# A change to a kernel

A Trainium2 kernel in Tile. Each change is traced through the code before it is run; then its result is given, and at the end why.

## The inputs

From the reference program:

~~~python
D_MODEL = 2048
BATCH = 1
SEQ = 256
DEPTH = 2
DEC_BATCH = 8
DEC_SEQ = 4
PAST_LEN = 1024
PAGE_SIZE = 128
N_A_LAYERS = DEPTH // 2
N_B_LAYERS = DEPTH - N_A_LAYERS
HGRN_EXPAND = 128
HGRN_HEADS = D_MODEL // HGRN_EXPAND
HGRN_DK = HGRN_EXPAND
HGRN_DV = D_MODEL // HGRN_HEADS
HGRN_WIDTH = HGRN_HEADS * HGRN_DK
HGRN_CHUNK = 16
ATTN_HEAD_DIM = 64
ATTN_Q_HEADS = D_MODEL // ATTN_HEAD_DIM
ATTN_KV_HEADS = max(1, ATTN_Q_HEADS // 8)
ATTN_GROUP = ATTN_Q_HEADS // ATTN_KV_HEADS
WINDOW = 128
ROT_DIM = ATTN_HEAD_DIM // 4
ROPE_THETA = 500000.0
D_FF = int(math.ceil(8 * D_MODEL / 3 / 256)) * 256
RMS_EPS = 1e-6
kernel_name = "yoco_hgrn2_swa_sink_decode_step"
_drawn_inputs = setup_inputs
def setup_inputs(seed: int = 0) -> dict:
    key = jax.random.key(seed)
    ks = jax.random.split(key, 24)
    f32 = jnp.float32
    def w(k, shape, fan_in):
        return jax.random.normal(k, shape, f32) * (fan_in ** -0.5)
    def gain(k, shape):
        return 1.0 + 0.02 * jax.random.normal(k, shape, f32)
    w_buf = min(WINDOW, PAST_LEN)
    return {
        "x_prompt": jax.random.normal(ks[0], (BATCH, SEQ, D_MODEL), f32),
        "x_sample": jax.random.normal(ks[1], (DEC_BATCH, DEC_SEQ, D_MODEL), f32),
        "state_hgrn": jax.random.normal(ks[2], (N_A_LAYERS, DEC_BATCH, HGRN_HEADS, HGRN_DK, HGRN_DV), f32),
        "cache_k_win": jax.random.normal(ks[3], (DEC_BATCH, w_buf, ATTN_KV_HEADS, ATTN_HEAD_DIM), f32),
        "cache_v_win": jax.random.normal(ks[4], (DEC_BATCH, w_buf, ATTN_KV_HEADS, ATTN_HEAD_DIM), f32),
        "norm_mix_pre": gain(ks[5], (DEPTH, D_MODEL)),
        "norm_mix_post": gain(ks[6], (DEPTH, D_MODEL)),
        "norm_ffn_pre": gain(ks[7], (DEPTH, D_MODEL)),
        "norm_ffn_post": gain(ks[8], (DEPTH, D_MODEL)),
        "hgrn_w_in": w(ks[9], (N_A_LAYERS, D_MODEL, 4 * HGRN_WIDTH), D_MODEL),
        "hgrn_lower_bounds": jax.random.normal(ks[10], (N_A_LAYERS + 1, HGRN_WIDTH), f32),
        "hgrn_g_norm": gain(ks[11], (N_A_LAYERS, HGRN_HEADS * HGRN_DV)),
        "hgrn_w_out": w(ks[12], (N_A_LAYERS, HGRN_WIDTH, D_MODEL), HGRN_WIDTH),
        "kv_norm": gain(ks[13], (D_MODEL,)),
        "w_kv": w(ks[14], (D_MODEL, 2 * ATTN_KV_HEADS * ATTN_HEAD_DIM), D_MODEL),
        "attn_w_q": w(ks[15], (N_B_LAYERS, D_MODEL, ATTN_Q_HEADS * ATTN_HEAD_DIM), D_MODEL),
        "attn_sinks": 0.5 * jax.random.normal(ks[16], (N_B_LAYERS, ATTN_Q_HEADS), f32),
        "attn_w_out": w(ks[17], (N_B_LAYERS, ATTN_Q_HEADS * ATTN_HEAD_DIM, D_MODEL), ATTN_Q_HEADS * ATTN_HEAD_DIM),
        "ffn_w_gate_up": w(ks[18], (DEPTH, D_MODEL, 2 * D_FF), D_MODEL),
        "ffn_w_down": w(ks[19], (DEPTH, D_FF, D_MODEL), D_FF),
    }
def setup_inputs(seed=0):
    import zlib
    import numpy as np
    out = dict(_drawn_inputs(seed))
    spreads = {}
    factors = {'norm_ffn_post': 3.258,
     'hgrn_g_norm': 2.737,
     'kv_norm': 20.877,
     'attn_sinks': 14.122,
     'cache_k_win': 8.0,
     'cache_v_win': 8.0}
    for name, (base, spread) in spreads.items():
        noise = np.random.default_rng([zlib.crc32(name.encode()), seed]).standard_normal(out[name].shape)
        drawn = base * np.exp(spread * noise) if base else spread * noise
        out[name] = __import__('jax').numpy.asarray(drawn.astype(out[name].dtype))
    for name, factor in factors.items():
        out[name] = (out[name] * factor).astype(out[name].dtype)
    return out
~~~

## The kernel

This version passes the check below. Parts that the changes do not touch are left out, as marked.

~~~python
from collections import deque
from contextlib import ExitStack
import numpy as np
import concourse.bass as bass
import concourse.bacc as bacc
import concourse.tile as tile
from concourse import mybir
from concourse.bass_utils import run_bass_kernel_spmd
F32 = mybir.dt.float32
F32R = mybir.dt.float32r
BF16 = mybir.dt.bfloat16
U8 = mybir.dt.uint8
AF = mybir.ActivationFunctionType
ALU = mybir.AluOpType
P = 128
D = 2048
KT = D // P
TP = 256
NB = 8
TS = 32
NT = TP + TS
H = 16
DFF = 5632
NF = DFF // P
HD = 64
NPAIR = 2
WIN = 128
PAST = 1024
EPS = 1e-6
NEG = -1.0e30
ROT = 16
THETA = 500000.0
LEVELS = (1, 2, 4, 8, 16, 32, 64)
ORDER = np.concatenate([np.arange(P), np.arange(TP - 1, P - 1, -1)])
NL = len(LEVELS)
LOW = 5
KQ = 4 * P + 2 * TS
NMASK = LOW * TS + (NL - LOW) * P + P + 2 * TS
FFN_PARTS = (16, 16, 12)
PROJ_BANKS = 5
LEAD = 4
LOOK = 4
ND1, W1, ND2, W2 = 12, 2, 24, 3
XDELAY = 16
REC_DELAY = 2
SPACE = 3
WORK = 10
SQ = 2
CUT_A, CUT_B = 8, 8
PACE = 1
STEADY = 3
TL = 4
LAG = 1
RDEL, RPER, HDEL = 0, 2, 2
H2, H3, SLOAD = 13, 9, 5
W0 = 0
QB, OB = 1, 2
VB0, VBN = 4, 2
NDV, TURN = 2, 2
DEC0, DECN = 5, 4
L0, PD0, PP0 = 2, 1, 2
PRE0, PRE1 = 2, 4
VIA_PE = (0, 1, 2, 3)
PTB, YA, YB = 1, 2, 2
SPLIT, SPLIT0 = 2, 1
GD, GP = 5, 2
BL = 2
WARM = 30
WARM0 = 8
EARLY = 2
TAIL = 2
MANUAL = {mybir.EngineType.PE, mybir.EngineType.Activation}
G_MIX_PRE, G_MIX_POST, G_FFN_PRE, G_FFN_POST = 0, 32, 64, 96
G_KV, G_GN, G_LB = 128, 144, 160
NG = 192
def weight_plan(I):
    plan = []
    for hd in range(H):
        plan += [I["w_in"][hd, c] for c in range(KT // 2)]
    def out(name, cuts):
        for k0, n in cuts:
            for mg in range(4):
                plan.extend(I[name][mg, k0 // 2 + c] for c in range(n // 2))
    def ffn(l):
        base = 0
        for n in FFN_PARTS:
            for g in range(n // 2):
                plan.extend(I["w_gu"][l, base // 2 + g, c] for c in range(KT // 2))
            for mg in range(4):
                plan.extend(I["w_dn"][l, mg, base // 2 + c] for c in range(n // 2))
            base += n
    def queries(qg):
        plan.extend(I["w_q"][qg, c] for c in range(KT // 2))
    out("w_oh", ((0, CUT_A), (CUT_A, KT - CUT_A)))
# ... lines 95 to 103 left out
def trunk(tc, I, O):
    nc = tc.nc
    ctx = ExitStack()
    const = ctx.enter_context(tc.tile_pool(name="const", bufs=1))
    xa = ctx.enter_context(tc.tile_pool(name="xa", bufs=4))
    wr = ctx.enter_context(tc.tile_pool(name="wr", bufs=3))
    wh = ctx.enter_context(tc.tile_pool(name="wh", bufs=LEAD + 1))
    wl = ctx.enter_context(tc.tile_pool(name="wl", bufs=LEAD + 1))
    sc = ctx.enter_context(tc.tile_pool(name="sc", bufs=2))
    pp = ctx.enter_context(tc.tile_pool(name="pp", bufs=PROJ_BANKS, space=bass.MemoryType.PSUM))
    pm = ctx.enter_context(tc.tile_pool(name="pm", bufs=8 - PROJ_BANKS, space=bass.MemoryType.PSUM))
    ctx.enter_context(tc.manual_schedule(engines=MANUAL))
    def mm(out, lhsT, rhs, start, stop):
        nc.tensor.matmul(out, lhsT, rhs, start=start, stop=stop, skip_group_check=True)
    def strided(t, start, dims):
        return bass.AP(t.tensor, t.offset + start, [t.ap[0], *dims])
    def small():
        return pm.tile([P, 512], F32, tag="pm", name="pm")
    def warm(n, rhs):
        ps = small()
        for _ in range(n):
            mm(ps[:, :rhs.shape[-1]], rhs[:, :P], rhs, True, True)
    def work(name):
        return sc.tile([P, NT], F32, tag="w", name=name, bufs=WORK)
    both = const.tile([P, NG + KT * NT], F32, name="both")
    gains, h = both[:, :NG], both[:, NG:].rearrange("p (k n) -> p k n", k=KT)
    def load_x(queue, k0, k1):
        a, b = NG * (k0 > 0) + NT * k0, NG + NT * k1
        queue.dma_start(both[:, a:b], I["x"][:, a:b])
    load_x(nc.scalar, 0, 1)
    load_x(nc.scalar, 1, 2)
    early = sc.tile([P, P], BF16, tag="nms", name="early", bufs=1)
    nc.vector.memset(early, 1.0)
    ident = const.tile([P, P], F32, name="ident")
    ones = const.tile([P, P], F32, name="ones")
    nc.vector.memset(ones, 1.0)
    epsb = const.tile([P, 1], F32, name="epsb")
    nc.vector.memset(epsb, EPS)
    tasks = []
    clock = [0]
    def launch(gen, delay=0, period=1, late=False):
        task = [clock[0] + 1 + delay, period, gen, late]
        tasks.append(task)
        return task
    def step(task):
        try:
            next(task[2])
            task[0] = clock[0] + task[1]
        except StopIteration:
            tasks.remove(task)
    def tick():
        clock[0] += 1
        for task in sorted(tasks, key=lambda t: t[3]):
            if task in tasks and task[0] <= clock[0]:
                step(task)
    def finish(task):
        while task in tasks:
            step(task)
    def drain():
        while tasks:
            tick()
# ... lines 165 to 169 left out
    def split_next():
        n = count[0]
        raw = borrowed[n] if n < EARLY else wr.tile([P, 2, 512], F32, tag="raw", name="raw")
        hi = wh.tile([P, 2, 512], F32R, tag="hi", name="hi")
        lo = wl.tile([P, 2, 512], F32R, tag="lo", name="lo")
        flat = [z.rearrange("p a b -> p (a b)") for z in (raw, hi, lo)]
        cuts = ((0, 256, 512, 1024), (0, 512, 1024))[n] if n < EARLY else (0, 1024)
        pieces = [[z[:, c0:c1] for z in flat] for c0, c1 in zip(cuts, cuts[1:])]
        for (c0, c1), (r, _, _) in zip(zip(cuts, cuts[1:]), pieces):
# ... lines 179 to 184 left out
    def next_weights(lead):
        lead = min(lead, 1 + count[1] // 2)
        while count[0] < min(len(plan), count[1] + 1 + lead):
            while lows and len(lows) > LAG - 1:
                lows.popleft()()
            split_next()
        while lows and len(ready) - len(lows) < 1 + (lead > LAG):
            lows.popleft()()
        count[1] += 1
        return ready.popleft()
    def project(nk, xs, done, prep=None, each=None, lead=STEADY, look=LOOK):
        accs = [pp.tile([P, 512], F32, tag="acc", name="acc")[:, :NT] for _ in range(4)]
        ahead = 0
        tail = TAIL if each is not None else 0
        def passes(kt, ms, hi, lo):
            xh, xl = xs(kt)
            ws = [[w[:, kt % 2, m * P:(m + 1) * P] for w in (hi, lo)] for m in ms]
            for m, (w1, w2) in zip(ms, ws):
                mm(accs[m], w1, xh, kt == 0, False)
                if count[1] > EARLY:
                    mm(accs[m], w2, xh, False, False)
            for m, (w1, w2) in zip(ms, ws):
                mm(accs[m], w1, xl, False, kt == nk - 1)
            if count[1] <= EARLY:
                for m, (w1, w2) in zip(ms, ws):
                    mm(accs[m], w2, xh, False, False)
# ... lines 211 to 233 left out
    def unload(accs):
        out = []
        for a in accs:
            t = work("un")
            nc.scalar.copy(t, a)
            out.append(t)
        return out
    def operand():
        return xa.tile([P, 8, 2, NT], F32R, tag="xa", name="xa")
    def mix_tile():
        return operand().bitcast(F32).rearrange("p a b n -> p (a b) n")
    def picker(tiles, base=0):
        return lambda kt: (tiles[(base + kt) // 8][:, (base + kt) % 8, 0, :], tiles[(base + kt) // 8][:, (base + kt) % 8, 1, :])
    def make_x(tiles, kt, gcol):
        xh, xl = picker(tiles)(kt)
        g = gains[:, gcol + kt:gcol + kt + 1]
        nc.scalar.activation(xh, h[:, kt, :], AF.Identity, scale=g)
        def low():
            nc.vector.scalar_tensor_tensor(xl, h[:, kt, :], g, xh.bitcast(F32), op0=ALU.mult, op1=ALU.subtract)
        return low
    def root_tables():
        nc.scalar.preload_act_table_set("natural_log_exp_and_others")
    def rsqrt_mean(out, y0, ms, totals, n):
        cuts = parts(len(totals))
        for c, total in zip(cuts, totals):
            nc.scalar.activation(y0[:, c], total, AF.Ln, bias=epsb, scale=1.0 / n)
        for c in cuts:
            nc.scalar.activation(y0[:, c], y0[:, c], AF.Exp, scale=-0.5)
        for c, total in zip(cuts, totals):
            nc.vector.tensor_scalar(ms[:, c], total, -0.5 / n, -0.5 * EPS, op0=ALU.mult, op1=ALU.add)
        for _ in range(2):
            for c in cuts:
                nc.vector.tensor_mul(ms[:, c], ms[:, c], y0[:, c])
        for c in cuts:
            nc.vector.scalar_tensor_tensor(out[:, c], ms[:, c], 1.5, y0[:, c], op0=ALU.add, op1=ALU.mult)
    def parts(n):
        return [slice(NT // n * z, NT // n * (z + 1)) for z in range(n)]
    class Norm:
        def __init__(self, name):
            self.r = sc.tile([P, NT], F32, tag=name, name=name, bufs=1)
            self.ss = sc.tile([P, 2, NT], F32, tag="ss", name="ss", bufs=1)
            self.n = 0
            self.ps = None
            self.kept = None
        def square(self, src):
            if self.n == 0:
                nc.scalar.activation(self.ss, src, AF.Square)
                self.n = 1
                return lambda: None
            sq = sc.tile([P, 2, NT], F32, tag="sq", name="sq", bufs=SQ)
            nc.scalar.activation(sq, src, AF.Square)
            return lambda: nc.vector.tensor_add(self.ss, self.ss, sq)
        def square_one(self, src):
            sq = sc.tile([P, 2, NT], F32, tag="sq", name="sq", bufs=SQ)
            nc.scalar.activation(sq[:, 0, :], src, AF.Square)
            return lambda: nc.vector.tensor_add(self.ss[:, 0, :], self.ss[:, 0, :], sq[:, 0, :])
        def keep(self, src):
            self.kept = sc.tile([P, 2, NT], F32, tag="sq", name="sq", bufs=SQ)
            nc.scalar.activation(self.kept[:, 0, :], src, AF.Square)
        def fold(self):
            nc.vector.tensor_add(self.ss[:, 0, :], self.ss[:, 0, :], self.ss[:, 1, :])
        def flush(self, n=1):
            self.ps = [small()[:, :NT // n] for _ in range(n)]
            for c, ps in zip(parts(n), self.ps):
                mm(ps, ones, self.ss[:, 0, c], True, False)
            for c, ps in zip(parts(n), self.ps):
                if self.kept is not None:
                    mm(ps, ones, self.kept[:, 0, c], False, False)
        def tail(self, src):
            sq = sc.tile([P, 2, NT], F32, tag="sq", name="sq", bufs=SQ)
            for c, ps in zip(parts(len(self.ps)), self.ps):
                nc.scalar.activation(sq[:, 0, c], src[:, c], AF.Square)
                mm(ps, ones, sq[:, 0, c], False, True)
        def finish(self):
            ms = sc.tile([P, NT], F32, tag="nms", name="nms", bufs=1)
            y0 = sc.tile([P, NT], F32, tag="ny0", name="ny0", bufs=1)
            rsqrt_mean(self.r, y0, ms, self.ps, D)
    def pre_norm(wait, delay=0, pace=None):
        norm = Norm("rpre")
# ... lines 313 to 330 left out
        return norm.r, launch(run(), delay=delay), pending
    def gain(mix, gcol, kt):
        nc.scalar.activation(mix[:, kt, :], mix[:, kt, :], AF.Identity, scale=gains[:, gcol + kt:gcol + kt + 1])
    def post_norm(mix, norm, gcol, then):
        norm.finish()
        for kt in range(13, KT):
            gain(mix, gcol, kt)
        xlows = deque()
        def prep(kt):
            if kt == 0:
                for k in range(2):
                    for c in parts(SPLIT0 if k == 0 else 1):
                        nc.vector.tensor_mul(mix[:, k, c], mix[:, k, c], norm.r[:, c])
                    for c in parts(SPLIT0 if k == 0 else 1):
                        nc.vector.tensor_add(h[:, k, c], h[:, k, c], mix[:, k, c])
            elif kt % 2 == 0:
                two, hh = mix[:, kt:kt + 2, :], h[:, kt:kt + 2, :]
                nc.vector.tensor_mul(two, two, norm.r.unsqueeze(1).broadcast_to([P, 2, NT]))
                xlows.popleft()()
                nc.vector.tensor_add(hh, hh, two)
                xlows.popleft()()
            xlows.append(then(kt))
            if kt == KT - 1:
                while xlows:
                    xlows.popleft()()
        return prep
    def partial(pick, n, mix, first, norm=None, gcol=None, fill=None):
        add = None
        def each(m, acc):
            nonlocal add
            dst = mix[:, 12 + m, :]
            if add is not None:
                add()
                add = None
            for c in parts(1 if m < 3 else SPLIT):
                nc.vector.tensor_add(dst[:, c], acc[:, c], dst[:, c])
            if m < 2:
                add = norm.square_one(dst)
                if m == 0:
                    gain(mix, gcol, 12)
            elif m == 2:
                norm.keep(dst)
            else:
                norm.flush(SPLIT)
                if fill is not None:
                    fill(PRE0)
                norm.tail(dst)
                if fill is not None:
                    fill(PRE1)
                else:
                    warm(WARM, pick(0)[0])
        for mg in range(4):
            def done(accs):
                dsts = [mix[:, 4 * mg + m, :] for m in range(4)]
                for m in range(4):
                    if first:
                        nc.scalar.copy(dsts[m], accs[m])
                    else:
                        nc.vector.tensor_add(dsts[m], accs[m], dsts[m])
                if norm is not None:
                    def squares(k):
                        one, two = norm.square(mix[:, k:k + 2, :]), norm.square(mix[:, k + 2:k + 4, :])
                        yield
                        one()
                        two()
                        for kt in range(k, k + 4):
                            gain(mix, gcol, kt)
                            if kt % 2:
                                yield
                        if k == 8:
                            norm.fold()
                    launch(squares(4 * mg))
            project(n, pick, done, each=each if norm is not None and mg == 3 else None)
    def ffn(x, r, rtask, pending, mix, prep, gcol, fill=None):
        def gate(accs, pick, g, free=False):
            t1s, t2s = [], []
            for a in range(2):
# ... lines 408 to 414 left out
            def rest():
                for a in range(2):
                    nc.vector.tensor_mul(t2s[a], t2s[a], t1s[a])
                    nc.scalar.copy(pick(2 * g + a)[0], t2s[a])
                yield
                for a in range(2):
                    ah, al = pick(2 * g + a)
                    nc.vector.tensor_sub(al, t2s[a], ah.bitcast(F32))
            launch(rest())
        norm = Norm("rpost")
# ... lines 425 to 429 left out
                    def done(accs):
                        raw = unload(accs)
                        pending.append(lambda: gate(raw, pick, 0))
                    project(KT, picker(x), done, prep, lead=BL)
                else:
                    def done(accs):
                        finish(rtask)
                        gate(accs, pick, g)
# ... lines 438 to 443 left out
    def out_proj(o, mix, cut, gcol):
        norm = Norm("rpost")
        partial(picker(o), cut, mix, True)
        drain()
        partial(picker(o, cut), KT - cut, mix, False, norm, gcol)
        return norm
    root_tables()
    ps = small()
    for _ in range(WARM0):
        mm(ps.rearrange("p (a b) -> p a b", a=4), early, early.unsqueeze(1).broadcast_to([P, 4, P]), True, True)
    x = [operand(), operand()]
    lb = const.tile([P, 3, H], F32, name="lb")
# ... lines 456 to 469 left out
    def lower_bound():
        b0, b1 = gains[:, G_LB:G_LB + H], gains[:, G_LB + H:G_LB + 2 * H]
        nc.vector.tensor_max(lb[:, 0, :], b0, b1)
        nc.vector.tensor_sub(lb[:, 1, :], b0, lb[:, 0, :])
        nc.vector.tensor_sub(lb[:, 2, :], b1, lb[:, 0, :])
        yield
        nc.scalar.activation(lb[:, 1:3, :], lb[:, 1:3, :], AF.Exp)
        yield
        nc.vector.tensor_add(lb[:, 0, :], lb[:, 1, :], lb[:, 2, :])
        nc.vector.reciprocal(lb[:, 0, :], lb[:, 0, :])
        nc.vector.tensor_mul(lb[:, 0, :], lb[:, 1, :], lb[:, 0, :])
        nc.vector.tensor_scalar(lb[:, 1, :], lb[:, 0, :], -1.0, 1.0, op0=ALU.mult, op1=ALU.add)
    with tc.tile_pool(name="hg", bufs=2) as hg:
        borrowed.extend(hg.tile([P, 2, 512], F32, tag=tag, name="raw", bufs=1) for tag in ("s0", "vb"))
        split_next()
        lmask = hg.tile([P, LOW, TS], U8, name="lmask", bufs=1)
        wmask = hg.tile([P, NL - LOW, P], U8, name="wmask", bufs=1)
        qmask = hg.tile([TS, 2, TS // 2], U8, name="qmask", bufs=1)
        imask = hg.tile([TS, TS], U8, name="imask", bufs=1)
        eyes = hg.tile([P, 2, TS], F32, name="eyes", bufs=1)
        second = hg.tile([P, P], U8, name="second", bufs=1)
        bmask = hg.tile([P, NB + 4], F32, name="bmask", bufs=1)
        scp = hg.tile([P, 2 * P], F32, name="scp", bufs=1)
        scs = hg.tile([P, TS], F32, name="scs", bufs=1)
        nc.gpsimd.memset(scs, 0.0)
        vs = hg.tile([P, P], F32, name="vs", bufs=1)
        nc.gpsimd.memset(vs, 0.0)
        def constants():
            wide = hg.tile([P, NMASK], mybir.dt.int32, tag="vb", name="wide", bufs=1)
# ... lines 499 to 511 left out
        ones_r = hg.tile([P, P], F32R, name="ones_r", bufs=1)
# ... lines 513 to 516 left out
        def gate_norm(items):
            y0 = hg.tile([P, 2, NT], F32, tag="y0", name="y0", bufs=1)
            yh = hg.tile([P, 2, NT], F32R, tag="yh", name="yh", bufs=1)
            yl = hg.tile([P, 2, NT], F32R, tag="ms", name="yl", bufs=1)
# ... lines 521 to 526 left out
            sums = [small() for _ in range(2)]
            for j, ps in enumerate(sums):
                mm(ps[:, :NT], ones_r, yh[:, j, :], True, False)
                mm(ps[:, :NT], ones_r, yl[:, j, :], False, True)
            ms = hg.tile([P, 2, NT], F32, tag="ms", name="ms", bufs=1)
            for j, ps in enumerate(sums):
                nc.scalar.activation(y0[:, j, :], ps[:, :NT], AF.Ln, bias=epsb, scale=1.0 / P)
                nc.vector.tensor_scalar(ms[:, j, :], ps[:, :NT], -0.5 / P, -0.5 * EPS, op0=ALU.mult, op1=ALU.add)
            nc.scalar.activation(y0, y0, AF.Exp, scale=-0.5)
            yield
            nc.vector.tensor_mul(ms, ms, y0)
            nc.vector.tensor_mul(ms, ms, y0)
            yield
            nc.vector.scalar_tensor_tensor(y0, ms, 1.5, y0, op0=ALU.add, op1=ALU.mult)
            yield
            for j, (hd, o_sb, gs) in enumerate(items):
                nc.vector.scalar_tensor_tensor(o_sb, o_sb, gains[:, G_GN + hd:G_GN + hd + 1], y0[:, j, :], op0=ALU.mult, op1=ALU.mult)
                nc.vector.tensor_mul(o_sb, o_sb, gs)
                nc.scalar.copy(o_pick(hd)[0], o_sb)
# ... lines 546 to 549 left out
        def evacuate(hd, accs, r):
            fg = hg.tile([P, NT], F32, tag="fg", name="fg", bufs=QB)
            kq = hg.tile([P, KQ], F32, tag="kq", name="kq", bufs=QB)
            gs = hg.tile([P, NT], F32, tag="gs", name="gs", bufs=3)
# ... lines 554 to 565 left out
        def recurrence(hd, delay, q, fg, kq, v, gs):
            ks, qs, q1 = kq[:, 4 * P:4 * P + TS], kq[:, 4 * P + TS:], kq[:, P:2 * P]
            s0 = hg.tile([P, NB, P], F32, tag="s0", name="s0", bufs=1)
            (nc.gpsimd if hd else nc.sync).dma_start(s0, I["s0"][hd])
            rv = hg.tile([P, 3, TS], F32, tag="rep", name="rep", bufs=QB)
# ... lines 571 to 578 left out
            tt = hg.tile([P, NT], F32, tag="tt", name="tt", bufs=QB)
            Ts = [fg]
            toff = 0
            def pair():
                nonlocal toff
                B = LEVELS[len(Ts) - 1]
                nb = (NT if B < 4 else TP) // (2 * B)
                Tv = Ts[-1][:, :2 * nb].rearrange("p (j two) -> p j two", two=2)
                Tn = tt[:, toff:toff + nb]
                toff += nb
                nc.vector.tensor_mul(Tn, Tv[:, :, 0], Tv[:, :, 1])
                Ts.append(Tn)
            def decay(*bs):
                t4 = Ts[2][:, TP // 4:NT // 4]
                for b in bs:
                    nc.scalar.activation(s0[:, b, :], s0[:, b, :], AF.Identity, scale=t4[:, b:b + 1])
            kms, qms = [], []
            def halves(li):
                B = LEVELS[li]
                return strided(kq, 0, [(2 * P + B, 2), (2 * B, P // B), (1, B)])
            def queries(li):
                B = LEVELS[li]
                return strided(kq, P, [(P + B, 2), (2 * B, P // (2 * B)), (1, B)])
            def merge(li):
                B = LEVELS[li]
                km = hg.tile([P, P], F32, tag="km", name="km", bufs=LOW + 1)
                nc.scalar.copy(km.rearrange("p (j s b) -> p j s b", s=2, b=B), strided(kq, 0, [(2 * B, P // (2 * B)), (3 * P + B, 2), (1, B)]))
                kms.append(km)
                if li < LOW:
                    qm = hg.tile([P, P], F32, tag="qm", name="qm", bufs=LOW)
                    nc.scalar.copy(qm.rearrange("p (s j b) -> p s j b", s=2, b=B), queries(li))
                    qms.append(qm)
            def scale(li):
                B = LEVELS[li]
                nc.vector.tensor_mul(halves(li), halves(li), strided(Ts[li], 1, [(-1, 2), (2, P // B), (0, B)]))
            few = hg.tile([P, 2, 2, TS], F32, tag="few", name="few", bufs=1)
            def sample_scale(li):
                B = LEVELS[li]
                n = TS // (2 * B)
                nc.scalar.copy(few[:, li].rearrange("p a c -> p (a c)"), kq[:, 4 * P:])
                kv = strided(kq, 4 * P, [(TS + B, 2), (2 * B, n), (1, B)])
                nc.vector.tensor_mul(kv, kv, strided(Ts[li], TP // B + 1, [(-1, 2), (2, n), (0, B)]))
            def wide_scores(li):
                B = LEVELS[li]
                n = P // (2 * B)
                ps = small()
                mm(ps[:, :P].rearrange("p (s j b) -> p s j b", s=2, b=B), kms.pop(0), queries(li), True, True)
                scale(li)
                def put():
                    nc.vector.copy_predicated(strided(scp, P, [(B - P, 2), (2 * B, n), (1, B)]),
                                              wmask[:, li - LOW].rearrange("p (s j b) -> p s j b", s=2, b=B),
                                              ps[:, :P].rearrange("p (s j b) -> p s j b", s=2, b=B))
                return put
            merge(0)
            yield
            pair()
            scale(0)
            sample_scale(0)
            merge(1)
# ... lines 638 to 648 left out
            rk = hg.tile([P, 3, TS], F32, tag="rep", name="rep", bufs=QB)
# ... lines 650 to 653 left out
            vt = hg.tile([P, 2, P], F32, tag="vt", name="vt", bufs=1)
            v3 = hg.tile([3 * TS, P], F32R, tag="v3", name="v3", bufs=1)
# ... lines 656 to 660 left out
            vb = hg.tile([3 * TS, NB, P], F32R, tag="vb", name="vb", bufs=1)
            def spread(b0, b1):
                nc.vector.tensor_tensor(vb[:, b0:b1], v3.bitcast(F32).unsqueeze(1).broadcast_to([3 * TS, b1 - b0, P]),
                                        bmask[:3 * TS, b0:b1].unsqueeze(2).broadcast_to([3 * TS, b1 - b0, P]), op=ALU.mult)
# ... lines 665 to 674 left out
            k3 = hg.tile([3 * TS, P], F32R, tag="k3", name="k3", bufs=1)
            nc.scalar.copy(k3, k3ps[:3 * TS, :P])
            nc.vector.tensor_sub(k3[2 * TS:3 * TS], k3ps[2 * TS:3 * TS, :P], k3[2 * TS:3 * TS].bitcast(F32))
            yield
            pair()
            ps, past = small(), small()
            for t in range(2):
                for g in range(4):
                    a = t * P + g * TS
                    mm(ps[TS * g:TS * (g + 1), t * TS:(t + 1) * TS], k0[:, a:a + TS], q[:, a:a + TS], True, True)
            for li in range(LOW):
                km, qm = kms.pop(0), qms.pop(0)
                for g in range(4):
                    a = slice(TS * g, TS * (g + 1))
                    mm(ps[a, (2 + li) * TS:(3 + li) * TS].rearrange("p (s c) -> p s c", s=2), km[:, a], strided(qm, TS * g // 2, [(P // 2, 2), (1, TS // 2)]), True, True)
            z = (2 + LOW) * TS
            mm(ps[:TS, z:z + TS], few[:, 0, 0, :], q[:, TP:NT], True, True)
            for li, B in ((0, 1), (1, 2)):
                mm(ps[:TS, z + TS + 16 * li:z + TS + 16 * li + 16].rearrange("p (j b) -> p j b", b=B), few[:, li, 0, :],
                   few[:, li, 1, :].rearrange("p (j two b) -> p j two b", two=2, b=B)[:, :, 1, :], True, True)
            for g in range(4):
                mm(past[TS * g:TS * (g + 1), :2 * P].rearrange("p (b c) -> p b c", b=2), qs, s0[:, 2 * g:2 * g + 2, :], True, True)
            cs = hg.tile([P, 2, TS], F32, tag="cs", name="cs", bufs=1)
            nc.vector.tensor_mul(cs, ps[:, :2 * TS].rearrange("p (t c) -> p t c", t=2), eyes)
            for li in range(LOW):
                B = LEVELS[li]
# ... lines 701 to 709 left out
            every = hg.tile([P, P], F32, tag="every", name="every", bufs=1)
            nc.scalar.copy(every, past[:, :P])
            nc.vector.copy_predicated(every, second, past[:, P:2 * P])
            yield
            pair()
            put = wide_scores(LOW)
            merge(NL - 1)
            nc.vector.tensor_tensor(scp.rearrange("p (t g c) -> p t g c", t=2, g=4), cs.unsqueeze(2).broadcast_to([P, 2, 4, TS]),
                                    bmask[:, NB:].unsqueeze(1).unsqueeze(3).broadcast_to([P, 2, 4, TS]), op=ALU.mult)
            spread(0, NB // 2)
            decay(*range(NB // 2))
            yield
            put()
            put = wide_scores(NL - 1)
            spread(NB // 2, NB)
            decay(*range(NB // 2, NB))
            def state(half):
                ps = small()
                mm(ps.rearrange("p (b c) -> p b c", b=4), k3, vb[:, 4 * half:4 * half + 4, :], True, True)
                sh = s0[:, 4 * half:4 * half + 4, :].rearrange("p b c -> p (b c)")
                nc.vector.tensor_add(sh, ps, sh)
            yield
            put()
            state(0)
            ps = small()
            for t in range(2):
                nc.tensor.transpose(ps[:, t * P:(t + 1) * P], kq[:, 3 * P * t:3 * P * t + P], ident)
            ktk = hg.tile([P, 2, P], F32, tag="ktk", name="ktk", bufs=1)
            nc.scalar.copy(ktk.rearrange("p a b -> p (a b)"), ps[:, :2 * P])
# ... lines 739 to 741 left out
            smid = hg.tile([P, P], F32, tag="smid", name="smid", bufs=1)
# ... lines 743 to 752 left out
            o_sb = hg.tile([P, NT], F32, tag="o", name="o", bufs=OB)
# ... lines 754 to 771 left out
            def begin(hd, accs, delay):
                nonlocal task
                if task is not None:
                    finish(task)
                vals = evacuate(hd, accs, r)
                task = launch(recurrence(hd, delay, *vals))
            def done(accs):
                if hd == 0:
                    raw = unload(accs)
                    pending.append(lambda: begin(0, raw, REC_DELAY))
                else:
                    finish(rtask)
                    begin(hd, accs, REC_DELAY)
            project(KT, picker(x), done, first_x if hd == 0 else None, look=L0 if hd == 0 else LOOK)
        mix = mix_tile()
        norm = out_proj(o_op, mix, CUT_A, G_MIX_POST)
# ... lines 788 to 790 left out
    with tc.tile_pool(name="mixa", bufs=1) as mp:
        mix = mp.tile([P, KT, NT], F32, name="mix")
        norm = ffn(x, r, rtask, pending, mix, prep, G_FFN_POST)
# ... lines 794 to 797 left out
        def make_xkv():
            low = None
            for kt in range(KT):
                nxt = make_x(xkv, kt, G_KV)
                if low is not None:
                    low()
                low = nxt
                yield
            low()
        xtask = launch(make_xkv(), delay=XDELAY)
        raw = [None] * 4
        def done(accs):
            raw[0] = unload(accs)
        project(KT, picker(x), done, prep, lead=BL)
    with tc.tile_pool(name="at", bufs=2) as at:
        tab = at.tile([P, 2, NT], F32, name="tab", bufs=1)
        nc.gpsimd.dma_start(tab, I["rope"])
        pmask = at.tile([P, P], F32, name="pmask", bufs=1)
        nc.gpsimd.dma_start(pmask, I["pmask"])
        newer = at.tile([P, P], U8, name="newer", bufs=1)
        wide = at.tile([P, P], mybir.dt.int32, tag="kc", name="wide", bufs=1)
        nc.gpsimd.dma_start(wide, I["newer"])
        def narrow():
            nc.vector.tensor_copy(newer, wide)
            yield
        launch(narrow(), delay=6)
        older = at.tile([P, P], F32, name="older", bufs=1)
        nc.gpsimd.dma_start(older, I["older"])
        smask = at.tile([P, 192], F32, name="smask", bufs=1)
        nc.gpsimd.dma_start(smask, I["smask"])
        sink_p = at.tile([P, NPAIR, 8, 2], F32, name="sink_p", bufs=1)
        nc.gpsimd.dma_start(sink_p, I["sink_p"])
        sink_s = at.tile([P, NPAIR, 2], F32, name="sink_s", bufs=1)
        nc.gpsimd.dma_start(sink_s, I["sink_s"])
        perm = [(i + 8) % 16 if i < 16 else i for i in range(32)]
        kk = at.tile([P, NPAIR, P + NT], F32, name="kk", bufs=1)
        vtok = at.tile([P, 3, 4 * HD], F32, name="vtok", bufs=1)
        vnew = at.tile([P, 4 * HD], F32, name="vnew", bufs=1)
        pnew = at.tile([P, 2, 2 * P], F32, name="pnew", bufs=1)
        nc.gpsimd.memset(vnew, 0.0)
        nc.gpsimd.memset(pnew, 0.0)
        qs = [at.tile([P, NB, 8, 4], F32, tag="qs", name="qs") for _ in range(NPAIR)]
        def rotate(acc, scale):
            t1, t2 = work("t1"), work("t2")
            nc.vector.stream_shuffle(t2, acc, perm)
            nc.vector.scalar_tensor_tensor(t1, acc, scale, tab[:, 0, :], op0=ALU.mult, op1=ALU.mult)
            def rest():
                nc.vector.scalar_tensor_tensor(t2, t2, scale, tab[:, 1, :], op0=ALU.mult, op1=ALU.mult)
                return t1, t2
            return rest
        def evacuate_kv(accs):
            rest = [rotate(accs[a], 1.0) for a in range(2)]
            vv = []
            back = at.tile([P, 2, P], F32, tag="kc", name="back", bufs=1)
# ... lines 852 to 863 left out
            def turn():
                for _ in range(TURN):
                    yield
                for a in range(2):
                    v = vv[a]
                    ps = small()
                    for t, tile in enumerate((v[:, :P], back[:, a, :], v[:, P:TP])):
                        nc.tensor.transpose(ps[:, t * P:(t + 1) * P], tile, ident)
                    nc.tensor.transpose(ps[:TS, 3 * P:], v[:, TP:NT], ident)
                    nc.scalar.copy(vtok[:, :, a * P:(a + 1) * P], ps[:, :3 * P].rearrange("p (a b) -> p a b", a=3))
                    nc.scalar.copy(vnew[:TS, a * P:(a + 1) * P], ps[:TS, 3 * P:])
            launch(turn())
        def evacuate_q(qgs):
            for qg in qgs:
                pair = qg // 2
                for m in range(4):
                    j = 4 * (qg % 2) + m
                    t1, t2 = rotate(raw[qg][m], HD ** -0.5)()
                    q = at.tile([P, TP], F32, tag="q", name="q", bufs=8)
                    nc.vector.tensor_add(q, t1[:, :TP], t2[:, :TP])
                    nc.vector.tensor_add(qs[pair][:, :, j, :], t1[:, TP:].rearrange("p (b i) -> p b i", b=NB), t2[:, TP:].rearrange("p (b i) -> p b i", b=NB))
                    heads[qg].append((pair, j, q))
                    yield
        def softmax_top(mx, sink):
            st = at.tile([P, 3, 4], F32, tag="st", name="st", bufs=3)
            m2, s2 = [z.rearrange("p (a b) -> p a b", a=2) for z in (mx, st[:, 1, :])]
            sink = sink.unsqueeze(2).broadcast_to([P, 2, 2])
            nc.vector.tensor_max(m2, m2, sink)
            nc.vector.tensor_sub(s2, sink, m2)
            nc.vector.tensor_scalar_mul(mx, mx, -1.0)
            return st
# ... lines 895 to 908 left out
        def add_max(out, ps, mask, acc):
            nc.vector.tensor_tensor_reduce(out, ps, mask, 1.0, 0.0, ALU.add, ALU.max, accum_out=acc)
        def prompt_heads(pair, j, q):
            s = at.tile([P, 2, 2, P], F32, tag="s", name="s")
            mx = at.tile([P, 4], F32, tag="mx", name="mx", bufs=3)
# ... lines 914 to 931 left out
            pt = at.tile([P, 2, 3, P], F32, tag="pt", name="pt", bufs=PTB)
# ... lines 933 to 948 left out
        def sample_heads(pair, qs):
            qv = qs.rearrange("p b j i -> p (b j i)")
            kc = at.tile([P, NB, WIN], F32, tag="kc", name="kc", bufs=1)
            nc.gpsimd.dma_start(kc, I["kc"][pair])
            vc = at.tile([P, NB, 2 * HD], F32, tag="vc", name="vc", bufs=1)
# ... lines 954 to 956 left out
            s = at.tile([P, 4, 160], F32, tag="ssm", name="ssm", bufs=1)
            mx = at.tile([P, 4], F32, tag="mx", name="mx", bufs=3)
# ... lines 959 to 976 left out
            pt = at.tile([P, 2, 2 * P], F32, tag="kc", name="pts", bufs=1)
# ... lines 978 to 1001 left out
        def head(qg, m):
            yield from prompt_heads(*heads[qg][m])
        def start_heads(qgs, delay, skip):
            for n, (qg, m) in enumerate((qg, m) for qg in qgs for m in range(4)):
                if n == skip:
                    launch(sample_heads(qg // 2, qs[qg // 2]), delay=delay + SPACE * n - SLOAD)
                launch(head(qg, m), delay=delay + SPACE * (n + (n >= skip)))
        heads = [[] for _ in range(4)]
        def first():
            for z in range(2):
                nc.vector.tensor_mul(tab[:, z, :], tab[:, z, :], r)
            launch(evacuate_q((0, 1)), delay=RDEL, period=RPER)
        pending.append(first)
        def done(accs):
            raw[1] = unload(accs)
        project(KT, picker(x), done)
        def done(accs):
            finish(rtask)
            evacuate_kv(unload(accs))
# ... lines 1021 to 1023 left out
        def done(accs):
            raw[2] = unload(accs)
            launch(evacuate_q((2,)))
        project(KT, picker(x), done)
        start_heads((2,), H2, 4)
        def done(accs):
            raw[3] = unload(accs)
            launch(evacuate_q((3,)))
        project(KT, picker(x), done)
        start_heads((3,), H3, 2)
        mix = mix_tile()
        norm = out_proj(o_op, mix, CUT_B, G_MIX_POST + KT)
# ... lines 1036 to 1038 left out
    with tc.tile_pool(name="mixb", bufs=1) as mp:
        mix = mp.tile([P, KT, NT], F32, name="mix")
        sums = []
        def fill(n):
            for _ in range(n):
                z = len(sums)
                t = 2 * VIA_PE[z // 2] + z % 2
                ps = (pp.tile([P, 512], F32, tag="acc", name="acc") if z < PROJ_BANKS else small())[:, :NT]
                mm(ps, ident, h[:, t, :], True, False)
                sums.append(ps)
        norm = ffn(x, r, rtask, pending, mix, prep, G_FFN_POST + KT, fill)
        norm.finish()
        for kt in range(13, KT):
            gain(mix, G_FFN_POST + KT, kt)
        for kt in range(0, KT, 2):
            two, hh = mix[:, kt:kt + 2, :], h[:, kt:kt + 2, :]
            nc.vector.tensor_mul(two, two, norm.r.unsqueeze(1).broadcast_to([P, 2, NT]))
            if kt // 2 in VIA_PE:
                for t in (kt, kt + 1):
                    z = 2 * VIA_PE.index(kt // 2) + t % 2
                    if z == len(sums):
                        fill(1)
                    mm(sums[z], ident, mix[:, t, :], False, True)
                    nc.scalar.copy(h[:, t, :], sums[z])
            else:
                nc.vector.tensor_add(hh, hh, two)
            nc.sync.dma_start(O["y"][:, kt:kt + 2, :], hh)
        drain()
    ctx.close()
def chunks(w, mt):
    k, m = w.shape
    ng = len(mt) // 4
    t = w.reshape(k // 256, 2, P, m // P, P)[:, :, :, mt, :].reshape(k // 256, 2, P, ng, 512)
    return np.ascontiguousarray(t.transpose(3, 0, 2, 1, 4)).reshape(ng, k // 256, P, 1024)
def cols(v):
    return np.asarray(v).reshape(-1, KT, P).transpose(2, 0, 1).reshape(P, -1)
def shape_constants():
# ... lines 1076 to 1080 left out
    def scores(B, c):
        return (s // (2 * B) % (c.shape[1] // (2 * B)) == c // (2 * B)) & (s // B % 2 != c // B % 2)
    masks = []
    for li, B in enumerate(LEVELS):
# ... lines 1085 to 1088 left out
    for B in LEVELS[:2]:
# ... lines 1090 to 1093 left out
    seq = np.tile(np.arange(TS)[:, None] // 4 == np.arange(NB)[None, :], (4, 1))
    c["bmask"] = np.concatenate([seq, s // TS == np.arange(4)[None, :]], 1).astype(np.float32)
    pos = np.concatenate([ORDER, np.tile(PAST + np.arange(4), NB)]).astype(np.float32)
# ... lines 1097 to 1115 left out
def kernel(**inputs):
    a = {n: np.asarray(v) for n, v in inputs.items()}
    A = shape_constants()
# ... lines 1119 to 1142 left out
    I = {n: nc.dram_tensor(n + "_in", v.shape, mybir.dt.from_np(v.dtype), kind="ExternalInput").ap() for n, v in A.items()}
    O = {n: nc.dram_tensor(n + "_out", s, F32, kind="ExternalOutput").ap() for n, s in outs.items()}
# ... lines 1145 to 1147 left out
    R = {n: np.asarray(res[n + "_out"]).reshape(s) for n, s in outs.items()}
# ... lines 1149 to 1157 left out
~~~

## The check

Each version is built for the chip and then run in the instruction-level simulator with its race detector on. The run must end, and the outputs must be finite and agree with the reference within bounds. A version can fail by a data race, a semaphore race, a deadlock, NaN or inf, wrong values, a read of memory that it has not written, or a refusal by the build. The simulator fills memory that was never written with NaN and refuses most reads of bytes that still belong to an earlier tile. Tile gives a tile its slot at its first write; tiles of one tag take their slots in the order in which the code first writes them, while other ready work may be reordered; a deadlock over slots is found when the kernel is built.

## Change 1, to the kernel above

~~~diff
--- before.py
+++ after.py
@@ -59,13 +59,12 @@
 NDV, TURN = 2, 2
 DEC0, DECN = 5, 4
 L0, PD0, PP0 = 2, 1, 2
-PRE0, PRE1 = 2, 4
-VIA_PE = (0, 1, 2, 3)
+VIA_PE = (1, 2, 4, 5)
 PTB, YA, YB = 1, 2, 2
-SPLIT, SPLIT0 = 2, 1
-GD, GP = 5, 2
+SPLIT, SPLIT0 = 2, 2
+GD, GP = 3, 2
 BL = 2
-WARM = 30
+WARM = 22
 WARM0 = 8
 EARLY = 2
 TAIL = 2
@@ -247,23 +246,21 @@
     def make_x(tiles, kt, gcol):
         xh, xl = picker(tiles)(kt)
         g = gains[:, gcol + kt:gcol + kt + 1]
-        nc.scalar.activation(xh, h[:, kt, :], AF.Identity, scale=g)
+        for c in parts(1 if kt else SPLIT0):
+            nc.scalar.activation(xh[:, c], h[:, kt, c], AF.Identity, scale=g)
         def low():
             nc.vector.scalar_tensor_tensor(xl, h[:, kt, :], g, xh.bitcast(F32), op0=ALU.mult, op1=ALU.subtract)
         return low
-    def root_tables():
-        nc.scalar.preload_act_table_set("natural_log_exp_and_others")
+    def root_tables(name="abs_reciprocal_sqrt_and_small"):
+        nc.scalar.preload_act_table_set(name)
     def rsqrt_mean(out, y0, ms, totals, n):
         cuts = parts(len(totals))
         for c, total in zip(cuts, totals):
-            nc.scalar.activation(y0[:, c], total, AF.Ln, bias=epsb, scale=1.0 / n)
+            nc.scalar.activation(y0[:, c], total, AF.Abs_reciprocal_sqrt, bias=epsb, scale=1.0 / n)
+        for c, total in zip(cuts, totals):
+            nc.vector.scalar_tensor_tensor(ms[:, c], total, n * EPS, y0[:, c], op0=ALU.add, op1=ALU.mult)
         for c in cuts:
-            nc.scalar.activation(y0[:, c], y0[:, c], AF.Exp, scale=-0.5)
-        for c, total in zip(cuts, totals):
-            nc.vector.tensor_scalar(ms[:, c], total, -0.5 / n, -0.5 * EPS, op0=ALU.mult, op1=ALU.add)
-        for _ in range(2):
-            for c in cuts:
-                nc.vector.tensor_mul(ms[:, c], ms[:, c], y0[:, c])
+            nc.vector.scalar_tensor_tensor(ms[:, c], ms[:, c], -0.5 / n, y0[:, c], op0=ALU.mult, op1=ALU.mult)
         for c in cuts:
             nc.vector.scalar_tensor_tensor(out[:, c], ms[:, c], 1.5, y0[:, c], op0=ALU.add, op1=ALU.mult)
     def parts(n):
@@ -339,17 +336,20 @@
         def prep(kt):
             if kt == 0:
                 for k in range(2):
-                    for c in parts(SPLIT0 if k == 0 else 1):
+                    for c in parts(SPLIT0):
                         nc.vector.tensor_mul(mix[:, k, c], mix[:, k, c], norm.r[:, c])
-                    for c in parts(SPLIT0 if k == 0 else 1):
+                    for c in parts(SPLIT0):
                         nc.vector.tensor_add(h[:, k, c], h[:, k, c], mix[:, k, c])
             elif kt % 2 == 0:
                 two, hh = mix[:, kt:kt + 2, :], h[:, kt:kt + 2, :]
                 nc.vector.tensor_mul(two, two, norm.r.unsqueeze(1).broadcast_to([P, 2, NT]))
                 xlows.popleft()()
                 nc.vector.tensor_add(hh, hh, two)
+                if xlows:
+                    xlows.popleft()()
+            xlows.append(then(kt))
+            if kt == 1:
                 xlows.popleft()()
-            xlows.append(then(kt))
             if kt == KT - 1:
                 while xlows:
                     xlows.popleft()()
@@ -372,11 +372,9 @@
                 norm.keep(dst)
             else:
                 norm.flush(SPLIT)
-                if fill is not None:
-                    fill(PRE0)
                 norm.tail(dst)
                 if fill is not None:
-                    fill(PRE1)
+                    fill(2 * len(VIA_PE))
                 else:
                     warm(WARM, pick(0)[0])
         for mg in range(4):
@@ -447,7 +445,7 @@
         drain()
         partial(picker(o, cut), KT - cut, mix, False, norm, gcol)
         return norm
-    root_tables()
+    root_tables("exp_and_others")
     ps = small()
     for _ in range(WARM0):
         mm(ps.rearrange("p (a b) -> p a b", a=4), early, early.unsqueeze(1).broadcast_to([P, 4, P]), True, True)
@@ -530,12 +528,10 @@
                 mm(ps[:, :NT], ones_r, yl[:, j, :], False, True)
             ms = hg.tile([P, 2, NT], F32, tag="ms", name="ms", bufs=1)
             for j, ps in enumerate(sums):
-                nc.scalar.activation(y0[:, j, :], ps[:, :NT], AF.Ln, bias=epsb, scale=1.0 / P)
-                nc.vector.tensor_scalar(ms[:, j, :], ps[:, :NT], -0.5 / P, -0.5 * EPS, op0=ALU.mult, op1=ALU.add)
-            nc.scalar.activation(y0, y0, AF.Exp, scale=-0.5)
-            yield
-            nc.vector.tensor_mul(ms, ms, y0)
-            nc.vector.tensor_mul(ms, ms, y0)
+                nc.scalar.activation(y0[:, j, :], ps[:, :NT], AF.Abs_reciprocal_sqrt, bias=epsb, scale=1.0 / P)
+                nc.vector.scalar_tensor_tensor(ms[:, j, :], ps[:, :NT], P * EPS, y0[:, j, :], op0=ALU.add, op1=ALU.mult)
+            yield
+            nc.vector.scalar_tensor_tensor(ms, ms, -0.5 / P, y0, op0=ALU.mult, op1=ALU.mult)
             yield
             nc.vector.scalar_tensor_tensor(y0, ms, 1.5, y0, op0=ALU.add, op1=ALU.mult)
             yield
@@ -604,10 +600,9 @@
                 km = hg.tile([P, P], F32, tag="km", name="km", bufs=LOW + 1)
                 nc.scalar.copy(km.rearrange("p (j s b) -> p j s b", s=2, b=B), strided(kq, 0, [(2 * B, P // (2 * B)), (3 * P + B, 2), (1, B)]))
                 kms.append(km)
-                if li < LOW:
-                    qm = hg.tile([P, P], F32, tag="qm", name="qm", bufs=LOW)
-                    nc.scalar.copy(qm.rearrange("p (s j b) -> p s j b", s=2, b=B), queries(li))
-                    qms.append(qm)
+                qm = hg.tile([P, P], F32, tag="qm", name="qm", bufs=LOW + 1)
+                nc.scalar.copy(qm.rearrange("p (s j b) -> p s j b", s=2, b=B), queries(li))
+                qms.append(qm)
             def scale(li):
                 B = LEVELS[li]
                 nc.vector.tensor_mul(halves(li), halves(li), strided(Ts[li], 1, [(-1, 2), (2, P // B), (0, B)]))
@@ -618,17 +613,12 @@
                 nc.scalar.copy(few[:, li].rearrange("p a c -> p (a c)"), kq[:, 4 * P:])
                 kv = strided(kq, 4 * P, [(TS + B, 2), (2 * B, n), (1, B)])
                 nc.vector.tensor_mul(kv, kv, strided(Ts[li], TP // B + 1, [(-1, 2), (2, n), (0, B)]))
-            def wide_scores(li):
+            def put(li, data):
                 B = LEVELS[li]
                 n = P // (2 * B)
-                ps = small()
-                mm(ps[:, :P].rearrange("p (s j b) -> p s j b", s=2, b=B), kms.pop(0), queries(li), True, True)
-                scale(li)
-                def put():
-                    nc.vector.copy_predicated(strided(scp, P, [(B - P, 2), (2 * B, n), (1, B)]),
-                                              wmask[:, li - LOW].rearrange("p (s j b) -> p s j b", s=2, b=B),
-                                              ps[:, :P].rearrange("p (s j b) -> p s j b", s=2, b=B))
-                return put
+                nc.vector.copy_predicated(strided(scp, P, [(B - P, 2), (2 * B, n), (1, B)]),
+                                          wmask[:, li - LOW].rearrange("p (s j b) -> p s j b", s=2, b=B),
+                                          data.unsqueeze(1).unsqueeze(2).broadcast_to([P, 2, n, B]))
             merge(0)
             yield
             pair()
@@ -677,6 +667,9 @@
             nc.vector.tensor_sub(k3[2 * TS:3 * TS], k3ps[2 * TS:3 * TS, :P], k3[2 * TS:3 * TS].bitcast(F32))
             yield
             pair()
+            scale(LOW)
+            spread(0, NB // 2)
+            yield
             ps, past = small(), small()
             for t in range(2):
                 for g in range(4):
@@ -688,12 +681,21 @@
                     a = slice(TS * g, TS * (g + 1))
                     mm(ps[a, (2 + li) * TS:(3 + li) * TS].rearrange("p (s c) -> p s c", s=2), km[:, a], strided(qm, TS * g // 2, [(P // 2, 2), (1, TS // 2)]), True, True)
             z = (2 + LOW) * TS
+            z1, z2 = z + 2 * TS, z + 3 * TS
+            km, qm = kms.pop(0), qms.pop(0)
+            for g in range(4):
+                a = slice(TS * g, TS * (g + 1))
+                c = (1 - g % 2) * (P // 2) + (g // 2) * TS
+                mm(ps[a, z1:z1 + TS], km[:, a], qm[:, c:c + TS], True, True)
             mm(ps[:TS, z:z + TS], few[:, 0, 0, :], q[:, TP:NT], True, True)
             for li, B in ((0, 1), (1, 2)):
                 mm(ps[:TS, z + TS + 16 * li:z + TS + 16 * li + 16].rearrange("p (j b) -> p j b", b=B), few[:, li, 0, :],
                    few[:, li, 1, :].rearrange("p (j two b) -> p j two b", two=2, b=B)[:, :, 1, :], True, True)
             for g in range(4):
                 mm(past[TS * g:TS * (g + 1), :2 * P].rearrange("p (b c) -> p b c", b=2), qs, s0[:, 2 * g:2 * g + 2, :], True, True)
+            for g in range(4):
+                ka, qa = (TS * g, 2 * P + P // 2) if g < 2 else (3 * P + TS * g, P)
+                mm(ps[TS * g:TS * (g + 1), z2:z2 + P // 2], kq[:, ka:ka + TS], kq[:, qa:qa + P // 2], True, True)
             cs = hg.tile([P, 2, TS], F32, tag="cs", name="cs", bufs=1)
             nc.vector.tensor_mul(cs, ps[:, :2 * TS].rearrange("p (t c) -> p t c", t=2), eyes)
             for li in range(LOW):
@@ -710,17 +712,14 @@
             every = hg.tile([P, P], F32, tag="every", name="every", bufs=1)
             nc.scalar.copy(every, past[:, :P])
             nc.vector.copy_predicated(every, second, past[:, P:2 * P])
-            yield
-            pair()
-            put = wide_scores(LOW)
-            merge(NL - 1)
             nc.vector.tensor_tensor(scp.rearrange("p (t g c) -> p t g c", t=2, g=4), cs.unsqueeze(2).broadcast_to([P, 2, 4, TS]),
                                     bmask[:, NB:].unsqueeze(1).unsqueeze(3).broadcast_to([P, 2, 4, TS]), op=ALU.mult)
-            spread(0, NB // 2)
+            put(LOW, ps[:, z1:z1 + TS])
+            put(NL - 1, ps[:, z2:z2 + P // 2])
+            pair()
+            scale(NL - 1)
             decay(*range(NB // 2))
             yield
-            put()
-            put = wide_scores(NL - 1)
             spread(NB // 2, NB)
             decay(*range(NB // 2, NB))
             def state(half):
@@ -729,7 +728,6 @@
                 sh = s0[:, 4 * half:4 * half + 4, :].rearrange("p b c -> p (b c)")
                 nc.vector.tensor_add(sh, ps, sh)
             yield
-            put()
             state(0)
             ps = small()
             for t in range(2):
@@ -1050,19 +1048,19 @@
         norm.finish()
         for kt in range(13, KT):
             gain(mix, G_FFN_POST + KT, kt)
-        for kt in range(0, KT, 2):
-            two, hh = mix[:, kt:kt + 2, :], h[:, kt:kt + 2, :]
-            nc.vector.tensor_mul(two, two, norm.r.unsqueeze(1).broadcast_to([P, 2, NT]))
-            if kt // 2 in VIA_PE:
-                for t in (kt, kt + 1):
-                    z = 2 * VIA_PE.index(kt // 2) + t % 2
-                    if z == len(sums):
-                        fill(1)
-                    mm(sums[z], ident, mix[:, t, :], False, True)
-                    nc.scalar.copy(h[:, t, :], sums[z])
-            else:
-                nc.vector.tensor_add(hh, hh, two)
-            nc.sync.dma_start(O["y"][:, kt:kt + 2, :], hh)
+        for pr in range(KT // 2):
+            n = 1 if pr in (0, KT // 2 - 1) else 2
+            for kt in range(2 * pr, 2 * pr + 2, n):
+                two, hh = mix[:, kt:kt + n, :], h[:, kt:kt + n, :]
+                nc.vector.tensor_mul(two, two, norm.r.unsqueeze(1).broadcast_to([P, n, NT]))
+                if pr in VIA_PE:
+                    for t in (kt, kt + 1):
+                        z = 2 * VIA_PE.index(pr) + t % 2
+                        mm(sums[z], ident, mix[:, t, :], False, True)
+                        nc.scalar.copy(h[:, t, :], sums[z])
+                else:
+                    nc.vector.tensor_add(hh, hh, two)
+                nc.sync.dma_start(O["y"][:, kt:kt + n, :], hh)
         drain()
     ctx.close()
 def chunks(w, mt):
~~~

### Trace

1. The hunks, in order.
- Constants: `PRE0`/`PRE1` go, `VIA_PE=(1,2,4,5)`, `SPLIT0=2`, `GD=3`, `WARM=22`.
- `make_x`: the kt 0 activation is cut in two 144-column halves.
- `root_tables` takes a set name; `rsqrt_mean` uses `Abs_reciprocal_sqrt` and one Newton step (tags `nms`, `ny0`, totals in `pm`).
- `prep`: the order of the `xlows` pops changes.
- `partial`: one `fill(8)` after `norm.tail` (tags `acc`, `pm`).
- Start: `root_tables("exp_and_others")`.
- `gate_norm`: the same new root (tags `y0`, `ms`).
- `merge`: always makes `qm`, bufs 6.
- `wide_scores` becomes `put(li, data)`; the wide matmuls move into `ps` at columns z1 and z2; `scale(LOW)` and `spread(0, 4)` move earlier.
- Final loop: pairs 0 and 7 go out one column block at a time.

2. Does any removed name survive? `PRE0`/`PRE1` were read only in `partial` as far as printed, and both uses are gone. `wide_scores` is called nowhere in the printed result. `root_tables()` without an argument may stand in left-out lines; the default name serves it.

3. `rsqrt_mean`. With y≈1/sqrt(total/n+EPS): ms=(total+n·EPS)·y, then ms·(-0.5/n)·y = -0.5·(total/n+EPS)·y². Then (ms+1.5)·y is the Newton step. The `scalar_tensor_tensor` reads one PSUM tensor (`total`) and one SBUF tensor (`y0`), which VectorE allows. `y0` is written by the activation in the loop before. `gate_norm` has the same algebra with P, and `ms` is complete for both j before the whole-tile multiply. The argument is at least EPS, so no infinity. The Trainium skill warns of accuracy issues with `Rsqrt`; it does not say how accurate this function is, and the Newton step squares a small relative error. Which set is active elsewhere rests on left-out lines; the skill says a back-end pass puts a load before every activation that needs one.

4. `prep` by hand.
- kt 0: mul and add in halves of columns 0–143 and 144–287, append low0.
- kt 1: append low1, pop low0.
- kt 2: multiply, pop low1, add; `if xlows:` is false; append low2.
- kt 3: append low3.
- kt 4: pops low2 and low3.
- kt 14: pops 12 and 13. kt 15: appends, then the `while` empties 14 and 15.

Every low runs once, none later than before, and `popleft` never meets an empty deque. In `make_x` both halves of `xh` are written before `low` is called.

5. `fill(8)`: can PSUM slots deadlock? `pp` has 5 banks and `pm` 8-5=3. `norm.flush(2)` takes two `pm` banks. z 0..4 take `acc`; the four project accumulators were read by `each`'s `tensor_add`, the last before `flush`. z 5 takes the third `pm` bank. z 6 and 7 must wait for the two `norm.ps` banks, whose last readers, the activation and `scalar_tensor_tensor` in `norm.finish()`, come later in the code.

6. Do those readers need anything behind z 6 on TensorE? They need the matmuls of `norm.tail`, which stand before `fill` in TensorE order; `epsb`; and `ms`/`y0` slots. ScalarE's order from the tail squares to `finish` holds nothing in the printed lines that reads `sums`. So ScalarE and VectorE read the totals, both banks free, and z 6 and 7 run. The manual order covers TensorE and ScalarE each in its own stream, and no cycle forms. The end of `ffn` is partly left out; no printed line there asks for a `pm` bank.

7. Final loop. `sums` has 8 entries: t = 2,3,4,5,8,9,10,11. pr=1: z=0,1 hold h[2], h[3]; pr=5: z=6,7 hold h[10], h[11]. Pairs in `VIA_PE` have n=2, so the inner t loop runs once. For pr 0 and 7, n=1 gives [P,1,NT] against a broadcast of [P,1,NT]. Each accumulation has its own bank, started by `fill` with start=True and ended with start=False, so it adds. The h column is overwritten only after that read.

8. Recurrence levels: is `Ts[5]` there for the earlier `scale(LOW)`? Earlier, `wide_scores(NL-1)` used `Ts[6]` with no pair after the one before `wide_scores(LOW)`. That pair therefore made at least `Ts[6]`, and the pair of the previous step at least `Ts[5]`. The new `scale(LOW)` follows that previous pair, and `scale(NL-1)` follows the second. Both entries exist.

9. `qm` and `km` for level 5. The old first `wide_scores` popped a sixth `km`, so `merge(5)` is in left-out lines before it, and it now also copies `queries(5)` into a sixth `qm` (bufs 6). The copy precedes `scale(LOW)`, as the old matmul's operand did. Pops: five in the loop, the sixth for z1.

10. Columns, B=32. `km` puts even 32-groups from block 0 and odd ones from block 3; `qm` columns 0–63 are block 1's even halves and 64–127 block 2's odd halves. Needed: g0→64, g1→0, g2→96, g3→32. Formula: (1-g%2)·64+(g//2)·32 gives 64, 0, 96, 32, a match. B=64: keys 0..63 from block 0 with queries 2P+64; keys 64..127 from block 3 with queries P..P+63. The code gives (32g, 320) and (384+32g, 128), right. They read `kq` after `scale(5)` and before `scale(6)` in code, the state from which the old level 6 was formed.

11. Is `put` the same? The destination and `wmask` are unchanged; data repeats over s and j, and for each key group the level's pairing leaves one (s, j) block, the one computed. The masks' build is partly left out, but their old use selected from the full product. The mask is SBUF and the data is the one PSUM tensor; a step-0 read of it is an ordinary pattern.

12. PSUM extent: z=224, z1=288, z2=320, end 384 of 512 columns, one bank. Every matmul has start=True, which by the skill clears bits and not data; nothing accumulates there. All four quadrants are written in z1 and z2, so the 128-partition reads meet written words. `scp` gets its `tensor_tensor` before the puts. Both banks are last read in the printed lines before the next yield.

13. Earlier `spread(0, 4)`: `v3` and `vb` are set up before it; v3's writers are in left-out lines, the printed ones between the new and old places do not write it. `past` reads `s0` before `decay`. Slot `vb` passes from an older tile whose readers Tile awaits.

14. Space: one more `qm` is 512 bytes; the total cannot be formed. `GD` shifts a launch in unseen lines.

15. Nothing fails in the printed lines. The riskiest new access is sums 6 and 7 waiting on `norm.ps` banks; it is closed by `norm.tail`'s matmuls standing before `fill`. The leftover doubt is the new activation's set and that slot wait at build. The forecast is a pass.

Verdict before the run: it passes the check (chance of passing: 80 in 100).

### Result

The version passed the check. It also gave the right result on a Trainium2 chip.

## Why change 1 passed

A near version produced NaN or inf:

~~~text
NonfiniteError: dt.float32@mix_20838_set:[[4608, 128], [1, 576]]_acted has 9 nonfinite elements, 0.01220703125%
~~~

From that version to this one (the hunks that bear on the fault; 14 others are left out):

~~~diff
--- before.py
+++ after.py
@@ -248,21 +247,19 @@
         xh, xl = picker(tiles)(kt)
         g = gains[:, gcol + kt:gcol + kt + 1]
-        nc.scalar.activation(xh, h[:, kt, :], AF.Identity, scale=g)
+        for c in parts(1 if kt else SPLIT0):
+            nc.scalar.activation(xh[:, c], h[:, kt, c], AF.Identity, scale=g)
         def low():
             nc.vector.scalar_tensor_tensor(xl, h[:, kt, :], g, xh.bitcast(F32), op0=ALU.mult, op1=ALU.subtract)
         return low
-    def root_tables():
-        nc.scalar.preload_act_table_set("abs_reciprocal_sqrt_and_small")
+    def root_tables(name="abs_reciprocal_sqrt_and_small"):
+        nc.scalar.preload_act_table_set(name)
     def rsqrt_mean(out, y0, ms, totals, n):
         cuts = parts(len(totals))
         for c, total in zip(cuts, totals):
             nc.scalar.activation(y0[:, c], total, AF.Abs_reciprocal_sqrt, bias=epsb, scale=1.0 / n)
+        for c, total in zip(cuts, totals):
+            nc.vector.scalar_tensor_tensor(ms[:, c], total, n * EPS, y0[:, c], op0=ALU.add, op1=ALU.mult)
         for c in cuts:
-            nc.scalar.activation(y0[:, c], y0[:, c], AF.Exp, scale=-0.5)
-        for c, total in zip(cuts, totals):
-            nc.vector.tensor_scalar(ms[:, c], total, -0.5 / n, -0.5 * EPS, op0=ALU.mult, op1=ALU.add)
-        for _ in range(2):
-            for c in cuts:
-                nc.vector.tensor_mul(ms[:, c], ms[:, c], y0[:, c])
+            nc.vector.scalar_tensor_tensor(ms[:, c], ms[:, c], -0.5 / n, y0[:, c], op0=ALU.mult, op1=ALU.mult)
         for c in cuts:
             nc.vector.scalar_tensor_tensor(out[:, c], ms[:, c], 1.5, y0[:, c], op0=ALU.add, op1=ALU.mult)
~~~

The place most easily broken is `rsqrt_mean`, where one function replaces a Ln and Exp pair. The version holds because the lines between the first activation and the last step were changed with it; the last step itself is unchanged. `AF.Abs_reciprocal_sqrt` leaves y0 near 1/sqrt(total/n+EPS), `ms` becomes -0.5·(total/n+EPS)·y0², and `op0=ALU.add` with 1.5 then `op1=ALU.mult` is one Newton step. `gate_norm` got the same form with P.

In the near version `Abs_reciprocal_sqrt` stood first but `nc.scalar.activation(y0[:, c], y0[:, c], AF.Exp, scale=-0.5)` remained. That line is right only after Ln. It gave exp(-0.5/sqrt(m)), a value below 1 that nears 1 as m grows, so for m well above 1 `out` comes to about -0.5·m in place of 1/sqrt(m). There the norm enlarges its input, and a later norm that meets a large input enlarges it again.

The message counts 9 of 128·576 = 73728 elements of a tensor named `mix`, which fits a pair of column blocks of a feed-forward `mix` after growth past fp32. Which instruction and which layer is not printed; an activation such as the `AF.Square` of `mix[:, k:k + 2, :]` is likely. The kernel before change 1 keeps Ln and Exp together, and the version after it has neither in this function. The rule is arithmetic in the code.

The trace in hindsight. The forecast was right. Step 3 decided it: its Newton algebra for `rsqrt_mean` is what the near version lacked; the near version's `gate_norm` is not printed. The recounts agree: three `pm` banks, eight `sums`, columns 224, 288, 320 and 384, group columns 64, 0, 96 and 32. The pass settles, for the build and the simulator, step 15's doubts about the activation's set and the slot wait of the last two `sums`, and step 3's accuracy doubt within the check's bounds; a right result on the chip was reported as well. Steps 9, 13 and 14 rested partly on left-out lines, as did step 6 for the end of `ffn`.

To carry over. When an activation in a multi-step formula is replaced, check that every later step that presumed the old function's output was changed with it, and redo the algebra from the new intermediate to the final value.
